# A change to a kernel

A Trainium2 kernel in raw Bass. Each change is traced through the code before it is run; then its result is given, and at the end why.

## The inputs

From the reference program:

~~~python
D_MODEL = 1024
BATCH = 1
SEQ = 512
DEPTH = 2
N_A_LAYERS = DEPTH // 2
N_B_LAYERS = DEPTH - N_A_LAYERS
HEAD_DIM = 64
EPS = 1e-6
ROPE_THETA = 10000.0
MLSTM_HEADS = 4
MLSTM_DV = (3 * D_MODEL // 4) // MLSTM_HEADS
MLSTM_DQK = MLSTM_DV // 2
MLSTM_QK_W = MLSTM_HEADS * MLSTM_DQK
MLSTM_V_W = MLSTM_HEADS * MLSTM_DV
MLSTM_CHUNK = 64
GATE_SOFTCAP = 15.0
M_INIT = -1e30
SWA_Q_HEADS = (3 * D_MODEL // 4) // HEAD_DIM
SWA_KV_HEADS = 4
SWA_Q_W = SWA_Q_HEADS * HEAD_DIM
SWA_KV_W = SWA_KV_HEADS * HEAD_DIM
SWA_WINDOW = 128
MEM_TOKENS = 256
MEM_HEADS = 4
MEM_HEAD_DIM = (D_MODEL // 4) // MEM_HEADS
MEM_W = MEM_HEADS * MEM_HEAD_DIM
A_IN_W = 2 * MLSTM_QK_W + 2 * MLSTM_V_W + 2 * MLSTM_HEADS + MEM_W
B_IN_W = SWA_Q_W + MEM_W
MIX_W = MLSTM_V_W + MEM_W
D_FF = ((8 * D_MODEL // 3 + 255) // 256) * 256
CHUNK = 64
Q_BLOCK = 128
N_MIXERS = 2
HEAD_DIM_2 = 128
N_MEM = 256
MEM_WIDTH = MEM_HEADS * HEAD_DIM_2
MIX_WIDTH = 2 * D_MODEL
CONV_WIDTH = MIX_WIDTH - MEM_WIDTH
def setup_inputs(seed=0):
    out = dict(first_inputs(seed))
    for name, value in second_inputs(seed + 1).items():
        if name != "x":
            out[name + "_2"] = value
    return out
def setup_inputs(seed=0):
    import zlib
    import numpy as np
    out = dict(_drawn_inputs(seed))
    spreads = {}
    factors = {'sinks_b': 6.921,
     'mem_ln_g_2': 7.032,
     'mem_ln_b_2': 8.0,
     'a_conv_b_2': 8.0,
     'a_ln_g_2': 6.067,
     'a_ln_b_2': 8.0,
     'a_post_b_2': 3.908,
     'b_w_mkv_2': 4.938,
     'b_post_b_2': 5.681}
    for name, (base, spread) in spreads.items():
        noise = np.random.default_rng([zlib.crc32(name.encode()), seed]).standard_normal(out[name].shape)
        drawn = base * np.exp(spread * noise) if base else spread * noise
        out[name] = __import__('jax').numpy.asarray(drawn.astype(out[name].dtype))
    for name, factor in factors.items():
        out[name] = (out[name] * factor).astype(out[name].dtype)
    return out
~~~

## The kernel

This version passes the check below. Parts that the changes do not touch are left out, as marked.

~~~python
import math
import numpy as np
import concourse.bass as bass
from concourse import mybir
F32 = mybir.dt.float32
F32R = mybir.dt.float32r
I32 = mybir.dt.int32
ALU = mybir.AluOpType
AF = mybir.ActivationFunctionType
AX = mybir.AxisListType
P = 128
D = 1024
KB = D // P
SEQ = 512
NT = SEQ // P
MEMT = 2
# ... lines 17 to 20 left out
UNIT = 2048
LH, LQK, LV = 4, 96, 192
A_IN = 2 * LH * LQK + 2 * LH * LV + 2 * LH + 256
A_CHUNK = A_IN // 6
# ... lines 25 to 29 left out
SH, SKV, HD = 12, 4, 64
DFF = 2816
FB = DFF // P
CONVW, TAPS = 1536, 31
CB = CONVW // P
AH = 12
# ... lines 36 to 38 left out
ALPHA = 4.0 ** 0.25
GC_MEM, GC_LNG, GC_LNB = (0, 8), 16, 24
# ... lines 41 to 51 stand in the diff
K_ID, K_ONE = 0, 128
K_BLOCK = 256
K_TRI, K_SWA, K_CAUS, K_INV = K_BLOCK, K_BLOCK + 128, K_BLOCK + 384, K_BLOCK + 896
K_END_1 = K_INV + 32
K_ADM, K_DIST, K_SLOPE = K_BLOCK, K_BLOCK + 512, K_BLOCK + 1024
N_CONST = K_SLOPE + AH
# ... lines 58 to 80 left out
A_SLOTS = [("a_glu", 0), ("a_glu", 1), ("a_glu", 2), ("a_glu", 10), ("a_glu", 3), ("a_mem_q", 0), ("a_glu", 4),
# ... lines 82 to 94 left out
ORDERED = unit_order()
U = {key: at for at, key in enumerate(ORDERED)}
# ... lines 97 to 107 left out
    def mark(self, *event, by=1):
        self.n += by
        if event:
            assert event not in self.table, event
            self.table[event] = self.name, self.n
        return self.sem, by
# ... lines 114 to 117 left out
        self.engine, self.tallies, self.covered = engine, tallies, {}
    def wait_ge(self, name, value):
        if value > self.covered.get(name, 0):
            self.covered[name] = value
            self.engine.wait_ge(self.tallies[name].sem, value)
# ... lines 123 to 129 left out
def build(nc, x_in, mem_in, mem2_in, pos_in, cols_in, rows_in, const_in, weights_in, out, known):
# ... lines 131 to 135 left out
    def after(*event):
        return known["events"][event] if known else ("loaded", 1)
    loaded, pooled, stored = tally("loaded"), tally("pool_loads"), tally("stored")
    parked_keys, parked_values = tally("parked_keys"), tally("parked_values")
# ... lines 140 to 142 left out
    hi, lo, used = tally("split_hi"), tally("split_lo"), tally("unit_used")
    T, A, V, G = tally("group_full"), tally("act_done"), tally("dve_done"), tally("pool_done")
    PE, ACT, DVE, POOL, SP = (Waits(e, tallies) for e in (pe, act, dve, pool, sp))
    mem_park = nc.dram_tensor("mem_park", (2, P, 2048), F32, kind="Internal").ap()
    at = [16512]
    def place(name, shape, dtype=F32, offset=None):
        size = 4 * int(np.prod(shape[1:]))
        if offset is None:
            offset, at[0] = at[0], at[0] + (size + 31) // 32 * 32
        return nc.alloc_sbuf_tensor_at(name, shape, dtype, offset=offset)
    const = place("const", [P, N_CONST])
    cols = place("cols", [P, N_COLS])
    row_a = place("row_a", [P, D])
    row_b = place("row_b", [P, D])
# ... lines 157 to 161 left out
    x_root = small[:, 0:4]
    small_rows = place("small_rows", [P, 32])
    x_res = place("x_res", [P, NT, D])
    x_base = at[0]
    XH = place("XH", [P, KB, SEQ], F32R)
    XL = place("XL", [P, KB, SEQ], F32R)
    RAW = [place(f"RAW{j}", [P, UNIT]) for j in range(2)]
    WH = [place(f"WH{j}", [P, UNIT], F32R) for j in range(2)]
    WL = [place(f"WL{j}", [P, UNIT], F32R) for j in range(2)]
    big = at[0]
# ... lines 172 to 174 left out
    T_buf = [place(f"T{j}", [P, SEQ], offset=x_base + 8192 + 2048 * j) for j in range(4)]
    S_lstm = [place(f"Sl{j}", [P, SEQ], offset=big + 4 * (j * A_IN + COL_MQ)) for j in range(4)]
    T_lstm = [place(f"Tl{j}", [P, SEQ], offset=big + 4 * (j * A_IN + COL_MQ) + 2048)[:, :] for j in range(4)]
    T_lstm += [row_b[:, 0:SEQ], row_b[:, SEQ:2 * SEQ]]
    c_row = place("c_row", [P, LH, SEQ], offset=big + 82048)
    diag = place("diag", [P, LH, SEQ], offset=big + 61568)
# ... lines 181 to 196 stand in the diff
    m2_parts = [place(f"m2_{part}", [P, KB, MEM], F32R, offset=o) for part, o in (("high", big + 16384), ("low", big + 77952))]
    scr2 = [place(f"scr2_{j}", [P, MEM], offset=big + 86144 + 1024 * j) for j in range(2)]
# ... lines 199 to 205 left out
    q_tok = place("q_tok", [P, NT, D], offset=big)
    kv_tok = place("kv_tok", [P, NT, 2 * SKV * HD], offset=big + 32768)
# ... lines 208 to 210 left out
    Y = place("Y", [P, MIXB, SEQ], offset=big)
# ... lines 212 to 245 left out
    ident = const[:, K_ID:K_ID + P]
    ones = const[:, K_ONE:K_ONE + P]
    def col(base, k):
        return cols[:, base + k:base + k + 1]
# ... lines 250 to 252 left out
    def take_bank(ring, *group):
        first, count = {"product": (0, 4), "spare": (4, 4), "all": (0, 8), "beside": (0, 2), "six": (2, 6), "five": (3, 5), "third": (2, 1), "fourth": (3, 1), "jobs": (6, 2), "sums": (7, 1)}[ring]
        b = first + turn.get(ring, 0) % count
        turn[ring] = turn.get(ring, 0) + 1
        if b in held:
            PE.wait_ge(*after("emptied", *held[b]))
        held[b] = group
        banks_of[group] = b
        return bank[b]
    def bank_of(*group):
        return bank[known["banks"][group] if known else 0]
    split, lowered, lowered_pool = [0], [0], [U[A_SLOTS[2]]]
    def load_units_sp():
        for u in range(2, N_UNITS):
            SP.wait_ge("split_lo", u - 1)
# ... lines 268 to 273 stand in the diff
            return
# ... lines 275 to 281 stand in the diff
        POOL.wait_ge("split_hi", u + 1)
        pool.tensor_tensor(WL[j][:, :], RAW[j][:, :], WH[j][:, :].bitcast(F32), ALU.subtract).then_inc(*lo.mark())
    def lower_dve():
        u, j = lowered[0], lowered[0] % 2
# ... lines 286 to 291 stand in the diff
        u, j = split[0], split[0] % 2
        s = slice(q * UNIT // 4, (q + 1) * UNIT // 4)
# ... lines 294 to 296 left out
        last = q == 3
        part = act.activation(WH[j][:, s], RAW[j][:, s], AF.Copy)
        part.then_inc(*(hi.mark() if last else A.mark("quarter", u, q)))
        split[0] += last
    def lower_quarter_dve(q):
        u, j = lowered[0], lowered[0] % 2
        s = slice(q * UNIT // 4, (q + 1) * UNIT // 4)
        last = q == 3
# ... lines 305 to 312 left out
        pe.matmul(ps, ah, bh, start=first, stop=False)
        pe.matmul(ps, ah, bl, start=False, stop=False)
        return pe.matmul(ps, al, bh, start=False, stop=last)
    FEATURE_STEPS = 18
    def feature_step_pe(k, u, n=SEQ, widths=(P, P), first=0, source=None, half=None,
# ... lines 318 to 320 left out
        if half is not None:
            n, first, at = SEQ // 2, SEQ // 2 * half, SEQ // 2 * half
# ... lines 323 to 338 left out
    def chunk_tile_pe(u, group, t, k0, n, k_blocks, tokens, per_unit=4, first=0, ring="product", last=False):
        ks, j = range(k0, min(k0 + per_unit, k_blocks)), u % 2
        if k0 == 0:
            take_bank(ring, *group, t)
        ps = bank[banks_of[(*group, t)]]
        for kb in ks:
            th, tl, k = tokens(kb)
            tt = slice(first + t * P, first + (t + 1) * P)
            s = slice((kb - k0) * n, (kb - k0 + 1) * n)
            mm = three_passes(ps[:, 0:n], th[:, k, tt], tl[:, k, tt], WH[j][:, s], WL[j][:, s],
                              kb == 0, kb == k_blocks - 1)
        if ks[-1] == k_blocks - 1:
            mm.then_inc(*(used if last else T).mark("full", *group, t))
        elif last:
            mm.then_inc(*used.mark())
    def chunk_unit_pe(u, group, k0, n, k_blocks, tiles, tokens, per_unit=4, first=0, ready=None, ring="product"):
# ... lines 355 to 360 left out
    def chunk_pe(u, group, n, k_blocks, tiles, tokens, per_unit=4, first=0, ready=None):
        for i, k0 in enumerate(range(0, k_blocks, per_unit)):
            chunk_unit_pe(u + i, group, k0, n, k_blocks, tiles, tokens, per_unit, first, ready)
    def from_x(kb):
        return XH, XL, kb
    def from_y(kb):
        return Y_high, Y_low, Y_ORDER[kb]
    def from_blocks(kb):
# ... lines 369 to 382 stand in the diff
                act.activation(ps, ps, AF.Square, scale=1.0 / 32, accum_out=sums(t)).then_inc(
                    *A.mark("emptied", *group, t))
        split_act()
    def chunk_out_dve(units=1):
        for _ in range(units):
            lower_dve()
    def first_loads_sp():
        sp.dma_start(mem_tok[0][:, :, :], mem_in[0].rearrange("(t p) d -> p t d", p=P)).then_inc(*mem_there.mark("mem", by=16))
        sp.dma_start(const[:, 0:K_END_1], const_in[:, 0:K_END_1]).then_inc(*loaded.mark(by=16))
        sp.dma_start(cols[:, :], cols_in).then_inc(*loaded.mark(by=16))
        sp.dma_start(pos[:, :], pos_in).then_inc(*loaded.mark("constants", by=16))
        for j in range(2):
            sp.dma_start(RAW[j][:, :], weights_in[j]).then_inc(*raw[j].mark("unit", j, by=16))
# ... lines 396 to 404 left out
    def load_row_pool(which, start, name, n=D):
        dst, there = {"a": (row_a, in_row_a), "b": (row_b, in_row_b)}[which]
        src = rows_in[start:start + n].rearrange("(a n) -> a n", a=1).partition_broadcast(P)
        pool.dma_start(dst[:, 0:n], src).then_inc(*there.mark("row", name, by=16))
    def root_pool(v, eps, name):
        pool.tensor_tensor(v, v, eps[:, 0:v.shape[-1]] if known else eps, ALU.add).then_inc(*G.mark())
        POOL.wait_ge(*G.so_far())
        pool.tensor_tensor(v, v, minus_half[:, 0:v.shape[-1]] if known else v, ALU.pow).then_inc(*G.mark("root", *name))
    def inverse_root_dve(v, eps, name):
        dve.tensor_scalar(v, v, eps, None, ALU.add).then_inc(*V.mark("spread", *name))
        DVE.wait_ge(*after("root", *name))
# ... lines 416 to 422 stand in the diff
            ps = take_bank(ring, *name, t, half)
            for q in range(4):
                kb = 4 * half + q
                mm = pe.transpose(ps[:, q * P:(q + 1) * P], src[:, t, kb * P:(kb + 1) * P], ident)
            mm.then_inc(*T.mark("full", *name, t, half))
    def parts_of_tile_act(name, t, high=None, halves=range(2)):
        high = XH if high is None else high
        for half in halves:
            ACT.wait_ge(*after("full", *name, t, half))
            act.activation(high[:, 4 * half:4 * half + 4, t * P:(t + 1) * P],
                           bank_of(*name, t, half)[:, :].rearrange("p (q n) -> p q n", q=4),
                           AF.Copy).then_inc(*A.mark("high", *name, t, half))
    def parts_of_tile_dve(name, t, parts=None, halves=range(2)):
        high, low = parts or (XH, XL)
        for half in halves:
            DVE.wait_ge(*after("high", *name, t, half))
            s = slice(4 * half, 4 * half + 4), slice(t * P, (t + 1) * P)
            dve.tensor_tensor(low[:, s[0], s[1]], bank_of(*name, t, half)[:, :].rearrange("p (q n) -> p q n", q=4),
                              high[:, s[0], s[1]].bitcast(F32), ALU.subtract).then_inc(*V.mark("emptied", *name, t, half))
    def last_mix(t):
        return mix_last[:, t, :]
# ... lines 444 to 450 stand in the diff
                       accum_out=mix_squares[:, c + 2 * t:c + 2 * t + 1]).then_inc(*A.mark("mix_squared", *group, t))
    def mix_scaled_dve(group, c, t, mix):
        DVE.wait_ge(*after("mix_squared", *group, t))
        dve.tensor_tensor(mix(t), bank_of(*group, t)[:, :], row_a[:, 512 * c:512 * c + 512], ALU.mult).then_inc(
            *V.mark("emptied", *group, t))
# ... lines 456 to 459 left out
    def updated_dve(name, t, mixes):
        DVE.wait_ge(*after("root", "mix", *name, t))
# ... lines 462 to 465 left out
    def x_sum_dve(name, t):
        DVE.wait_ge(*after("squared", *name, t))
        dve.tensor_scalar(x_root[:, t:t + 1], x_root[:, t:t + 1], EPS, None, ALU.add).then_inc(*V.mark("x_sum", *name, t))
    def power_pool(v, event, name):
        POOL.wait_ge(*after(*event))
        pool.tensor_tensor(v, v, minus_half[:, 0:1], ALU.pow).then_inc(*G.mark("root", *name))
    def tail_pe(name, group, u, k0, k_blocks, tokens, pre):
        for t, b in TAIL:
            if t == 0:
                PE.wait_ge("split_lo", u + b + 1)
            if (t, b) == (3, 1):
                turn_normed_pe(name, 0, pre)
# ... lines 478 to 485 stand in the diff
            feature_step_pe(k, u, half=0)
        turn_normed_pe(name, 2, pre)
        for k in range(FEATURE_STEPS):
            if k == KB:
                turn_normed_pe(name, 3, pre)
            feature_step_pe(k, u + 1, half=0)
        PE.wait_ge(*after("emptied", *name, NT - 1, 1))
# ... lines 493 to 499 stand in the diff
            squares_act(name, t, True)
# ... lines 501 to 546 stand in the diff
            root_pool(x_root[:, t:t + 1], rms_eps, ("x", *name, t))
# ... lines 548 to 560 stand in the diff
        for kb in blocks:
            ps = take_bank("spare", name, kb)
            for t in range(MEMT):
                mm = pe.transpose(ps[:, t * P:(t + 1) * P], src[:, t, kb * P:(kb + 1) * P], ident)
            mm.then_inc(*T.mark("full", name, kb))
    def turn_memory_act(name, g, first, blocks=range(KB)):
        for kb in blocks:
            ACT.wait_ge(*after("full", name, kb))
            act.activation(XH[:, kb, first:first + MEM], bank_of(name, kb)[:, 0:MEM], AF.Copy,
                           scale=col(g, kb)).then_inc(*A.mark("high", name, kb))
    def turn_memory_dve(name, g, first):
        for kb in range(KB):
# ... lines 573 to 576 left out
    def turn_memory2_pe():
        PE.wait_ge(*after("m2_scaled"))
        for pair in range(KB // 2):
            ps = take_bank("spare", "m2", pair)
            for q in range(2 * MEMT):
                half, t = divmod(q, MEMT)
# ... lines 583 to 588 left out
        for kb in range(KB):
# ... lines 590 to 594 left out
        for kb in range(KB):
# ... lines 596 to 614 left out
    def memory_keys_pe():
# ... lines 616 to 619 left out
        for layer in range(2):
            PE.wait_ge(*after("emptied", f"m1_{layer}", KB - 1))
            features_pe(M1 + 2 * layer, n=MEM, first=MEM * layer)
            if layer == 0:
# ... lines 624 to 630 stand in the diff
            *A.mark("m1_squared"))
# ... lines 632 to 645 left out
        parts_of_tile_act(("n0",), 0)
        parts_of_tile_act(("n0",), 1)
# ... lines 648 to 650 left out
        parts_of_tile_act(("n0",), 2)
        parts_of_tile_act(("n0",), 3)
        rotary_act()
    def memory_keys_dve():
        m1 = mem_tok[0]
        DVE.wait_ge(*after("mem"))
        dve.tensor_tensor_reduce(row_b[:, :], m1[:, 0, :], m1[:, 0, :], 1.0 / D, 0.0, ALU.mult, ALU.add,
                                 small[:, 0:1]).then_inc(*V.mark("m1_squares"))
# ... lines 659 to 665 left out
        turn_memory_dve("m1_0", GC_MEM[0], 0)
# ... lines 667 to 679 stand in the diff
        rotary_dve()
    def memory2_dve():
        m2 = mem_tok[1]
        DVE.wait_ge(*after("mem2"))
        for t in range(MEMT):
            layer_norm_stats_dve(m2[:, t, :], t)
            dve.tensor_scalar(m2[:, t, :], m2[:, t, :], small[:, 100 + 2 * t:101 + 2 * t],
                              small[:, 101 + 2 * t:102 + 2 * t], ALU.subtract, ALU.mult).then_inc(
# ... lines 688 to 695 stand in the diff
        pool.dma_start(mem_tok[1][:, :, :], mem2_in[0].rearrange("(t p) d -> p t d", p=P)).then_inc(
            *mem2_there.mark("mem2", by=16))
# ... lines 698 to 756 left out
            chunk_tile_pe(U["in_a", 0], ("in_a", 0), t, 0, A_CHUNK, KB, from_x, last=t == NT - 1)
# ... lines 758 to 773 left out
    def in_a_out_act(i):
        for t in range(NT):
# ... lines 776 to 783 stand in the diff
            if i == 3:
# ... lines 785 to 848 left out
        ps = take_bank("spare", "log_sums")
# ... lines 850 to 861 left out
        act.activation(gates, gates, AF.Tanh, scale=1.0 / SOFTCAP).then_inc(*A.mark())
# ... lines 863 to 894 left out
    TURN_STEPS = {PER_TILE * t + 12 + 2 * half: (t, half) for t in range(NT) for half in range(2)}
    def S_of(i, w, layer=0):
        return (S_buf if layer else S_lstm)[i % 4][:, 0:w]
    def T_of(i, w, layer=0):
# ... lines 899 to 904 left out
        u, kb = U["in_a", 2 * LAST + b], 4 * b + q
# ... lines 906 to 910 left out
        mm = three_passes(bank[banks_of["in_a", LAST, t]][:, 0:A_CHUNK], XH[:, kb, tt], XL[:, kb, tt], WH[u % 2][:, s],
                          WL[u % 2][:, s], kb == 0, kb == KB - 1)
# ... lines 913 to 922 left out
        u, kb = U["out", 0, b], 4 * b + q
# ... lines 924 to 985 left out
    def turn_scores_pe(name, S, w, ring="all"):
        ps = take_bank(ring, "turn", *name)
# ... lines 988 to 1081 left out
    def memory_job_act(stage, i, k, layer, turned_before=()):
# ... lines 1083 to 1102 left out
            dve.tensor_scalar(mixed[:, t, 768 + h * 64:832 + h * 64], bank_of("mem_out", layer, k)[:, 0:64], stat(4, i),
                              None, ALU.mult).then_inc(*V.mark("emptied", "mem_out", layer, k))
    head_squares = small[:, 64:80]
    def head_square_act(j):
# ... lines 1107 to 1110 left out
        act.activation(squares_junk[j % 2][:, :], mixed[:, t, h * LV:(h + 1) * LV], AF.Square, scale=LV ** -0.5,
                       accum_out=head_squares[:, j:j + 1]).then_inc(*A.mark("head_squared", j))
    def head_norm_pool():
        for j in range(LH * NT):
            mean_square = head_squares[:, j:j + 1]
            POOL.wait_ge(*after("head_squared", j))
            pool.tensor_scalar(mean_square, mean_square, EPS, None, ALU.add).then_inc(*G.mark())
            POOL.wait_ge(*G.so_far())
            pool.tensor_tensor(mean_square, mean_square, minus_half[:, 0:1], ALU.pow).then_inc(*G.mark("head_root", j))
    def head_norm_dve(j):
        t, h = divmod(j, LH)
        s = slice(h * LV, (h + 1) * LV)
        DVE.wait_ge(*after("head_root", j))
        DVE.wait_ge(*after("head_factor", t))
        dve.scalar_tensor_tensor(out=mixed[:, t, s], in0=mixed[:, t, s], scalar=head_squares[:, j:j + 1],
# ... lines 1126 to 1132 stand in the diff
        head_norm_pool()
    def turn_mixed_pe(layer, ready):
        for event in ready:
            PE.wait_ge(*after(*event))
        for kb in range(KB):
            ps = take_bank("spare", "mixed", layer, kb)
            for t in range(NT):
                mm = pe.transpose(ps[:, t * P:(t + 1) * P], mixed[:, t, kb * P:(kb + 1) * P], ident)
            mm.then_inc(*T.mark("full", "mixed", layer, kb))
    def turn_mixed_act(layer):
        for kb in range(KB):
# ... lines 1144 to 1146 left out
        for kb in range(KB):
# ... lines 1148 to 1152 left out
    def out_first_pe(layer, ready=()):
# ... lines 1154 to 1157 left out
        else:
            PE.wait_ge("split_lo", U["out", 0, 1] + 1)
            for t, b in LATE_TILE:
                PE.wait_ge(*after("emptied", "mixed", 0, t, 1))
                chunk_tile_pe(U["out", 0, b], ("out", 0, 0), t, 4 * b, 512, KB, from_x, ring="fourth",
                              last=t == NT - 1)
        tail_pe(("n1", layer), ("out", layer, 1), U["out", layer, 2], 0, KB, from_x, True)
        head_pe(("n1", layer), U["ffn_in", layer, 0], True)
    def out_first_act(layer):
# ... lines 1167 to 1172 left out
        tail_act(("n1", layer), ("out", layer, 1), True)
    def out_first_dve(layer):
        if layer:
            turn_mixed_dve(layer)
        lower_dve()
        DVE.wait_ge(*after("row", f"mix_post{layer}"))
# ... lines 1179 to 1198 stand in the diff
            if i >= 2:
                ACT.wait_ge(*after("hidden", layer, i - 2))
            act.activation(silu[i % 2], bank_of(u, 0)[:, :], AF.Silu).then_inc(*A.mark("emptied", u, 0))
            ACT.wait_ge(*after("emptied", u, 1))
            act.activation(HH[:, i, :], silu[i % 2], AF.Copy).then_inc(*A.mark("hidden_high", layer, i))
            split_act()
        for _ in range(5):
            split_act()
        for t in range(NT):
# ... lines 1208 to 1215 stand in the diff
            DVE.wait_ge(*after("full", u, 1))
            dve.tensor_tensor(silu[i % 2], silu[i % 2], bank_of(u, 1)[:, :], ALU.mult).then_inc(*V.mark("emptied", u, 1))
            DVE.wait_ge(*after("hidden_high", layer, i))
            dve.tensor_tensor(HL[:, i, :], silu[i % 2], HH[:, i, :].bitcast(F32), ALU.subtract).then_inc(
                *V.mark("hidden", layer, i))
            lower_dve()
        for _ in range(5):
            lower_dve()
        DVE.wait_ge(*after("row", f"ffn_post{layer}"))
        for t in range(NT):
# ... lines 1226 to 1270 stand in the diff
                PE.wait_ge(*after("rotated", "k"))
                turn_all_pe("kT", kv_tok, range(2))
                turn_memory2_pe()
    def turn_all_pe(name, src, blocks, ring="spare"):
        for c in blocks:
# ... lines 1276 to 1278 left out
            mm.then_inc(*T.mark("full", name, c))
    def turn_all_act(name, blocks, dst):
        for c in blocks:
            ACT.wait_ge(*after("full", name, c))
            act.activation(dst[:, c, :], bank_of(name, c)[:, :], AF.Copy).then_inc(*A.mark("emptied", name, c))
    def in_b_act():
# ... lines 1285 to 1309 stand in the diff
        for b in range(2):
            DVE.wait_ge(*after("emptied", "kT", b))
# ... lines 1312 to 1317 left out
        chunk_out_dve(units=2)
    def rotate_dve(buf, heads, group, first, name, tiles=range(NT), scratch=0):
        for t in tiles:
            DVE.wait_ge(*after("emptied", *group, t))
# ... lines 1322 to 1350 left out
    for e, (layer, unit, k) in enumerate(BESIDE):
# ... lines 1352 to 1362 left out
        layer, unit, k = BESIDE[e]
# ... lines 1364 to 1384 left out
        layer, unit, k = BESIDE[e]
# ... lines 1386 to 1404 left out
        for layer in range(2):
# ... lines 1406 to 1453 left out
        keys = kT if h % 2 == g % 2 else kT_swapped
        if (t, h) == (0, 2 * LATE_BLOCKS[0]):
            PE.wait_ge(*after("emptied", "qT", LATE_BLOCKS[-1]))
        ps = take_bank("six", "swa", i - 16)
# ... lines 1458 to 1479 left out
    def sliding_dve():
        for n, step in enumerate(SLIDE_ORDER):
# ... lines 1482 to 1505 left out
                beside_dve(other)
# ... lines 1507 to 1513 stand in the diff
    JOB_DELAYS = (1, 3, 4, 5)
# ... lines 1515 to 1522 left out
    def second_memory_job(layer, t, h, S_ring, T_ring, i):
        kv = kv2[layer]
        return dict(query=Y[:, AH + h, t * P:(t + 1) * P], keys=kv[:, h * MEM:(h + 1) * MEM], width=MEM,
                    value=lambda c: kv[:, 1024 + 512 * c + h * P:1024 + 512 * c + (h + 1) * P], S=S_ring[i % len(S_ring)],
                    T=T_ring[i % len(T_ring)], out=Y[:, AH + h, t * P:(t + 1) * P], bias=None, rings=(len(S_ring), len(T_ring)))
# ... lines 1528 to 1547 left out
        S = job["S"][:, 0:w]
# ... lines 1549 to 1571 left out
        S = job["S"][:, 0:w]
# ... lines 1573 to 1594 left out
            dve.scalar_tensor_tensor(out=job["S"][:, 0:job["width"]], in0=dist, scalar=slope, in1=chosen, op0=ALU.mult,
                                     op1=ALU.add).then_inc(*V.mark("bias", name, i))
# ... lines 1597 to 1638 left out
        for row in rows:
# ... lines 1640 to 1725 left out
    def copy_features_act(u, dst, func=AF.Copy, widths=(P, P)):
# ... lines 1727 to 1805 left out
        dve.tensor_tensor(conv_in[c][:, PAD:PAD + SEQ], glu_buffer(c), bank_of(u, 0)[:, :], ALU.mult).then_inc(*V.mark("emptied", u, 0))
# ... lines 1807 to 1819 left out
        key, taps, jobs = A_SLOTS[s - 1], taps_in(s), jobs_in(s)
# ... lines 1821 to 1917 left out
        for c, (dst, w) in enumerate(targets):
# ... lines 1919 to 1938 left out
        ps = take_bank("spare", "values")
# ... lines 1940 to 1942 left out
        ps = take_bank("spare", "wi")
# ... lines 1944 to 2177 left out
        for first in range(0, NT, 2):
# ... lines 2179 to 2182 left out
    def last_pool():
        for i in range(16 * NT - 4, 16 * NT):
            POOL.wait_ge(*after("full", "out", "dsa", i))
# ... lines 2186 to 2192 left out
    def program_pe():
        memory_keys_pe()
# ... lines 2195 to 2205 stand in the diff
        gate_b_pe()
        last_pe()
    def program_act():
        memory_keys_act()
# ... lines 2210 to 2220 stand in the diff
        gate_b_act()
        last_act()
    def program_dve():
        memory_keys_dve()
# ... lines 2225 to 2235 stand in the diff
        gate_b_dve()
        last_dve()
    def program_pool():
# ... lines 2239 to 2250 stand in the diff
    program_sp()
    program_pe()
# ... lines 2253 to 2256 left out
def pack_weights(a):
    units = {}
# ... lines 2259 to 2262 left out
        units[key] = np.zeros((P, UNIT), np.float32)
        units[key][:, :flat.shape[1]] = flat
    def token_chunks(names, w, n, per_unit=4):
        r = rows_of(w)
        parts = [(c, k) for c in range(0, w.shape[1], n) for k in range(0, r.shape[1], per_unit)]
# ... lines 2268 to 2286 left out
    for layer in range(2):
        feature_blocks([("mem_kv", layer, 0)], a["w_mem_kv"][layer], run(0, 2))
        token_chunks([("mem_kv", layer, 1)], a["w_mem_kv"][layer][:, 256:], 256, per_unit=8)
    for layer, w in enumerate((a["a_w_mkv_2"][0], a["b_w_mkv_2"][0])):
# ... lines 2291 to 2296 left out
    for layer in range(2):
# ... lines 2298 to 2318 left out
def kernel(**inputs):
# ... lines 2320 to 2322 left out
    def by_feature(v):
        return v.reshape(-1, P).T
# ... lines 2325 to 2335 stand in the diff
        "positions": np.ascontiguousarray(a["positions"].reshape(NT, P).T),
        "cols": np.ascontiguousarray(cols), "rows": rows, "constants": constants(),
# ... lines 2338 to 2347 left out
~~~

## The check

Each version is built for the chip and then run in the instruction-level simulator with its race detector on. The run must end, and the outputs must be finite and agree with the reference within bounds. A version can fail by a data race, a semaphore race, a deadlock, NaN or inf, wrong values, a read of memory that it has not written, or a refusal by the build. The simulator fills memory that was never written with NaN and refuses most reads of bytes that still belong to an earlier tile. The race detector takes semaphore waits and drains, with what follows from them, as order. Queue order serves between TensorE's matmuls and transposes, except in the row-tile case below; on another engine it does not order a compute instruction's write after an earlier compute instruction's read, whatever the distance. It also counts as data races, when nothing orders them, two engines on one PSUM bank and 32-partition quadrant, reads included; two matmuls from different row tiles of one tiling mode into one bank and quadrant; and two Pool instructions in which different Q7 cores both read or both write the same 16 partitions, the cores being counted from each operand's start partition. A wait on an engine's compute instruction covers its earlier compute instructions. Most reads of SBUF or PSUM bytes last written under another tensor's name are refused, padding included.

## Change 1, to the kernel above

~~~diff
--- before.py
+++ after.py
@@ -41,11 +41,13 @@
 GC_TAP = 32
 GC_CB = GC_TAP + CB * TAPS
 GC_CG, GC_CBETA = GC_CB + CB, GC_CB + 2 * CB
-N_COLS = GC_CB + 3 * CB
+GC_MIXPRE = GC_CB + 3 * CB, GC_CB + 3 * CB + 8
+GC_FFNPRE = GC_CB + 3 * CB + 16, GC_CB + 3 * CB + 24
+GC_KV = GC_CB + 3 * CB + 32
+N_COLS = GC_KV + 8
 R_MIXPOST, R_FFNPOST = (0, 2048), (1024, 3072)
 R_APG, R_APB, R_BPG, R_BPB = 4096, 5120, 6144, 7168
-R_MIXPRE, R_FFNPRE, R_KV = (8192, 9216), (10240, 11264), 12288
-R_MLSTM = 13312
+R_MLSTM = 8192
 R_GATE = R_MLSTM + LH * LV
 R_SINK = R_GATE + 2 * LH
 N_ROWS = R_SINK + SH
@@ -181,16 +183,17 @@
     scr = place("scr", [P, 176], offset=big + 94336)
     squares_junk = [place(f"squares_junk{j}", [P, LV], offset=big + 95040 + 768 * j) for j in range(2)]
     angles = place("angles", [P, 384], offset=big + 32768)
-    mix_ffn = place("mix_ffn", [P, NT, 512], offset=x_base + 24576)
     HH = place("HH", [P, FB, SEQ], F32R, offset=big)
     HL = place("HL", [P, FB, SEQ], F32R, offset=big + FB * SEQ * 4)
     xn = place("xn", [P, NT, D], offset=big + 45056)
     xn_first = place("xn_first", [P, NT, D], offset=big + 73728)
     mix_last = place("mix_last", [P, NT, 512], offset=big)
     mix_out = place("mix_out", [P, NT, 512], offset=big + 8192)
-    mix_late = [place("mix_late", [P, 2, 512], offset=big + 2 * FB * SEQ * 4), row_b[:, :].rearrange("p (t d) -> p t d", t=2)]
-    KVH = place("KVH", [P, KB, SEQ], F32R, offset=big + 16384)
-    KVL = place("KVL", [P, KB, SEQ], F32R, offset=big + 61440)
+    mix_ffn = [[const[:, K_CAUS:K_CAUS + 512], place("mix_ffn0", [P, 512], offset=big + 94336)[:, :],
+                row_b[:, 0:512], row_b[:, 512:1024]],
+               [place(f"mix_ffn1_{t}", [P, 512], offset=big + 2 * FB * SEQ * 4 + 2048 * t)[:, :] for t in range(2)]
+               + [row_b[:, 0:512], row_b[:, 512:1024]]]
+    root_diag = [row_b[:, t * P:(t + 1) * P] for t in range(NT)]
     proj = place("proj", [P, NT, A_IN], offset=big)
     mem_kv1 = [place("mem_kv1_0", [P, 2, 2, 256], offset=big + 41088),
                place("mem_kv1_1", [P, 2, 2, 256], offset=big + 90240)]
@@ -268,6 +271,12 @@
             sp.dma_start(RAW[u % 2][:, :], weights_in[u]).then_inc(*raw[u % 2].mark("unit", u, by=16))
     def unit_there(u):
         return raw[u % 2].name, 16 * (u // 2 + 1)
+    def gained_blocks(u):
+        matrix, *layer, i = ORDERED[u]
+        n, base, first = {"in_a": (A_CHUNK, GC_MIXPRE[0], 4 * (i % 2)), "kv": (512, GC_KV, 4 * (i % 2)),
+                          "in_b": (512, GC_MIXPRE[1], 4 * (i % 2)),
+                          "ffn_in": (256, GC_FFNPRE[layer[0] if layer else 0], 0)}.get(matrix, (0, 0, 0))
+        return [(slice(q * n, (q + 1) * n), col(base, first + q)) for q in range(KB if n == 256 else 4)] if n else []
     def split_act():
         u, j = split[0], split[0] % 2
         if u >= N_UNITS:
@@ -275,7 +284,12 @@
         split[0] += 1
         ACT.wait_ge(*unit_there(u))
         ACT.wait_ge("unit_used", u - 1)
-        act.activation(WH[j][:, :], RAW[j][:, :], AF.Copy).then_inc(*hi.mark())
+        blocks = gained_blocks(u)
+        for q, (s, gain) in enumerate(blocks):
+            act.activation(WH[j][:, s], RAW[j][:, s], AF.Copy, scale=gain).then_inc(
+                *(hi.mark() if q == len(blocks) - 1 else A.mark("block", u, q)))
+        if not blocks:
+            act.activation(WH[j][:, :], RAW[j][:, :], AF.Copy).then_inc(*hi.mark())
     def lower_pool():
         u, j = lowered_pool[0], lowered_pool[0] % 2
         lowered_pool[0] += 1
@@ -286,6 +300,14 @@
         if u >= N_UNITS:
             return
         lowered[0] += 1
+        blocks = gained_blocks(u)
+        for q, (s, gain) in enumerate(blocks):
+            last = q == len(blocks) - 1
+            DVE.wait_ge(*(("split_hi", u + 1) if last else after("block", u, q)))
+            dve.scalar_tensor_tensor(out=WL[j][:, s], in0=RAW[j][:, s], scalar=gain, in1=WH[j][:, s].bitcast(F32),
+                                     op0=ALU.mult, op1=ALU.subtract).then_inc(*(lo.mark() if last else V.mark()))
+        if blocks:
+            return
         DVE.wait_ge("split_hi", u + 1)
         dve.tensor_tensor(WL[j][:, :], RAW[j][:, :], WH[j][:, :].bitcast(F32), ALU.subtract).then_inc(*lo.mark())
     def split_quarter_act(q):
@@ -369,14 +391,14 @@
         return Y_high, Y_low, kb
     def from_h(kb):
         return HH, HL, kb
-    def chunk_out_act(group, tiles, dst, sums=None, units=1):
+    def chunk_out_act(group, tiles, dst, sums=None, units=1, scale=lambda t: 1.0):
         for _ in range(units - 1):
             split_act()
         for t in range(tiles):
             ACT.wait_ge(*after("full", *group, t))
             ps = bank_of(*group, t)[:, 0:dst(t).shape[-1]] if known else bank[0]
             if sums is None:
-                act.activation(dst(t), ps, AF.Copy).then_inc(*A.mark("emptied", *group, t))
+                act.activation(dst(t), ps, AF.Copy, scale=scale(t)).then_inc(*A.mark("emptied", *group, t))
             else:
                 act.activation(dst(t), ps, AF.Copy).then_inc(*A.mark())
                 ACT.wait_ge(*A.so_far())
@@ -416,7 +438,7 @@
     def inverse_root_pool(v, name):
         POOL.wait_ge(*after("spread", *name))
         pool.tensor_tensor(v, v, minus_half[:, 0:v.shape[-1]] if known else v, ALU.pow).then_inc(*G.mark("root", *name))
-    def normed_rows(name):
+    def squares_of(name):
         return xn_first if name == ("n0",) else xn
     def turn_tile_pe(name, src, t, ring="spare", halves=range(2)):
         for half in halves:
@@ -444,7 +466,7 @@
     def out_mix(t):
         return mix_out[:, t, :]
     def ffn_mix(layer):
-        return lambda t: mix_late[t // 2][:, t % 2, :] if layer else mix_ffn[:, t, :]
+        return lambda t: mix_ffn[layer][t]
     def mix_squares_act(group, c, t, mix):
         ACT.wait_ge(*after("full", *group, t))
         act.activation(mix(t), bank_of(*group, t)[:, :], AF.Square, scale=1.0 / 32,
@@ -478,8 +500,16 @@
             chunk_tile_pe(u + b, group, t, k0 + 4 * b, 512, k_blocks, tokens, last=t == NT - 1)
         turn_normed_pe(name, 1, pre)
     def turn_normed_pe(name, t, pre):
-        PE.wait_ge(*after("normed" if pre else "updated", *name, t))
-        turn_tile_pe(name, normed_rows(name) if pre else x_res, t)
+        PE.wait_ge(*after("root_diag" if pre else "updated", *name, t))
+        if not pre:
+            turn_tile_pe(name, x_res, t)
+            return
+        for half in range(2):
+            ps = take_bank("spare", *name, t, half)
+            for q in range(4):
+                kb = 4 * half + q
+                mm = pe.matmul(ps[:, q * P:(q + 1) * P], x_res[:, t, kb * P:(kb + 1) * P], root_diag[t], start=True, stop=True)
+            mm.then_inc(*T.mark("full", *name, t, half))
     def head_pe(name, u, pre):
         PE.wait_ge(*after("emptied", *name, 1, 1))
         for k in range(FEATURE_STEPS):
@@ -493,7 +523,7 @@
         for b in range(2):
             for k in range(FEATURE_STEPS):
                 feature_step_pe(k, u + b, half=1)
-    def tail_act(name, group, pre, high=None):
+    def tail_act(name, group, pre, rooted=False):
         for t in range(2):
             mix_squares_act(group, 1, t, last_mix)
         for t in range(2 if pre else 0):
@@ -501,46 +531,54 @@
         split_act()
         for t in range(2):
             mix_squares_act(group, 1, 2 + t, last_mix)
-            parts_of_tile_act(name, t, high)
+            parts_of_tile_act(name, t)
         split_act()
+        for t in range(2 if rooted else 0):
+            squares_act(name, t, True)
         for t in range(2, NT if pre else 2):
             squares_act(name, t, True)
         for t in range(2, NT):
-            parts_of_tile_act(name, t, high)
-    def tail_dve(name, group, mixes, row, parts=None):
+            parts_of_tile_act(name, t)
+        for t in range(2, NT if rooted else 2):
+            squares_act(name, t, True)
+    def tail_dve(name, group, mixes, pre, rooted=False):
         for t in range(2):
             mix_scaled_dve(group, 1, t, last_mix)
             mix_sum_dve(name, t)
         for t in range(2):
             updated_dve(name, t, mixes)
-        if row:
+        if pre:
             for t in range(2):
                 x_sum_dve(name, t)
             for t in range(2):
-                normed_dve(name, t, row)
+                root_diag_dve(name, t)
         for t in range(2):
             mix_scaled_dve(group, 1, 2 + t, last_mix)
             mix_sum_dve(name, 2 + t)
             if t == 0:
                 lower_dve()
-            parts_of_tile_dve(name, t, parts)
+            parts_of_tile_dve(name, t)
         for t in range(2, NT):
             updated_dve(name, t, mixes)
-        if row:
+        if pre:
             for t in range(2, NT):
                 x_sum_dve(name, t)
         lower_dve()
-        if row:
+        if pre:
             for t in range(2, NT):
-                normed_dve(name, t, row)
+                root_diag_dve(name, t)
         for t in range(2, NT):
-            parts_of_tile_dve(name, t, parts)
-    def tail_pool(name, pre):
+            parts_of_tile_dve(name, t)
+        for t in range(NT if rooted else 0):
+            x_sum_dve(name, t)
+    def tail_pool(name, pre, rooted=False):
         for first in range(0, NT, 2):
             for t in range(first, first + 2):
                 power_pool(mix_root[:, t:t + 1], ("mix_sum", *name, t), ("mix", *name, t))
             for t in range(first, first + 2 if pre else first):
                 power_pool(x_root[:, t:t + 1], ("x_sum", *name, t), ("x", *name, t))
+        for t in range(NT if rooted else 0):
+            power_pool(x_root[:, t:t + 1], ("x_sum", *name, t), ("x", *name, t))
     def norm_pool(name):
         for t in range(NT):
             POOL.wait_ge(*after("squared", *name, t))
@@ -548,13 +586,11 @@
     def squares_act(name, t, update):
         if update:
             ACT.wait_ge(*after("updated", *name, t))
-        act.activation(normed_rows(name)[:, t, :], x_res[:, t, :], AF.Square, scale=1.0 / 32, accum_out=x_root[:, t:t + 1]).then_inc(
+        act.activation(squares_of(name)[:, t, :], x_res[:, t, :], AF.Square, scale=1.0 / 32, accum_out=x_root[:, t:t + 1]).then_inc(
             *A.mark("squared", *name, t))
-    def normed_dve(name, t, row):
-        DVE.wait_ge(*after("row", row))
+    def root_diag_dve(name, t):
         DVE.wait_ge(*after("root", "x", *name, t))
-        dve.scalar_tensor_tensor(out=normed_rows(name)[:, t, :], in0=x_res[:, t, :], scalar=x_root[:, t:t + 1], in1=row_b[:, :],
-                                 op0=ALU.mult, op1=ALU.mult).then_inc(*V.mark("normed", *name, t))
+        dve.tensor_scalar(root_diag[t], ident, x_root[:, t:t + 1], None, ALU.mult).then_inc(*V.mark("root_diag", *name, t))
     def parts_there_pe(name):
         PE.wait_ge(*after("emptied", *name, NT - 1, 1))
     def turn_memory_pe(name, src, blocks=range(KB)):
@@ -624,7 +660,8 @@
                 turn_memory_pe("m1_1", mem_tok[0], range(KB // 2, KB))
             chunk_pe(M1 + 2 * layer + 1, ("mem_v", layer), 256, KB, MEMT, from_x, per_unit=KB, first=MEM * layer)
             for t in range(2 * layer, 2 * layer + 2):
-                turn_normed_pe(("n0",), t, True)
+                PE.wait_ge(*after("x"))
+                turn_tile_pe(("n0",), x_res, t)
     def memory_keys_act():
         ACT.wait_ge(*after("mem"))
         act.activation(row_a[:, :], mem_tok[0][:, 1, :], AF.Square, scale=1.0 / 32, accum_out=small[:, 1:2]).then_inc(
@@ -667,13 +704,8 @@
         lower_dve()
         lower_dve()
         turn_memory_dve("m1_1", GC_MEM[1], MEM)
-        DVE.wait_ge(*after("x"))
-        for t in range(2):
-            normed_dve(("n0",), t, "mix_pre0")
         for layer in range(2):
             lower_dve()
-            for t in range(2, NT if layer == 0 else 2):
-                normed_dve(("n0",), t, "mix_pre0")
             for t in range(2 * layer, 2 * layer + 2):
                 parts_of_tile_dve(("n0",), t)
             lower_dve()
@@ -688,8 +720,6 @@
                 *(V.mark("m2_scaled") if t else V.mark()))
     def memory_keys_pool():
         inverse_root_pool(small[:, 0:MEMT], ("m1",))
-        POOL.wait_ge(*after("m1_squares"))
-        load_row_pool("b", R_MIXPRE[0], "mix_pre0")
         norm_pool(("n0",))
     def load_memory2_pool():
         POOL.wait_ge(*after("full", "ffn_out", 0, 1, NT - 1))
@@ -776,8 +806,9 @@
             in_a_tile_act(i, t)
     def in_a_tile_act(i, t):
         ACT.wait_ge(*after("full", "in_a", i, t))
-        act.activation(proj[:, t, i * A_CHUNK:(i + 1) * A_CHUNK], bank_of("in_a", i, t)[:, 0:A_CHUNK], AF.Copy).then_inc(
-            *A.mark("emptied", "in_a", i, t))
+        ACT.wait_ge(*after("root", "x", "n0", t))
+        act.activation(proj[:, t, i * A_CHUNK:(i + 1) * A_CHUNK], bank_of("in_a", i, t)[:, 0:A_CHUNK], AF.Copy,
+                       scale=x_root[:, t:t + 1]).then_inc(*A.mark("emptied", "in_a", i, t))
     def in_a_act():
         for i in range(LAST):
             split_act()
@@ -1126,7 +1157,7 @@
                                  in1=proj[:, t, COL_O + h * LV:COL_O + (h + 1) * LV], op0=ALU.mult,
                                  op1=ALU.mult).then_inc(*V.mark("head_normed", j))
     def mlstm_pool():
-        POOL.wait_ge(*after("normed", "n0", NT - 1))
+        POOL.wait_ge(*after("m1_squares"))
         load_row_pool("b", R_MLSTM, "mlstm", LH * LV)
         POOL.wait_ge(*after("m1_squared"))
         load_row_pool("a", R_MIXPOST[0], "mix_post0")
@@ -1179,20 +1210,20 @@
         for t in range(NT):
             mix_scaled_dve(("out", layer, 0), 0, t, out_mix)
         lower_dve()
-        tail_dve(("n1", layer), ("out", layer, 1), (out_mix, last_mix), f"ffn_pre{layer}")
-    def out_first_pool(layer, row_free):
-        POOL.wait_ge(*after(*row_free))
-        load_row_pool("b", R_FFNPRE[layer], f"ffn_pre{layer}")
+        tail_dve(("n1", layer), ("out", layer, 1), (out_mix, last_mix), True)
+    def out_first_pool(layer):
         tail_pool(("n1", layer), True)
-    def feed_forward_pe(layer, pre):
+    def feed_forward_pe(layer):
         for i in range(2, FB):
             features_pe(U["ffn_in", layer, i])
         PE.wait_ge(*after("hidden", layer, FB - 1))
         chunk_pe(U["ffn_out", layer, 0], ("ffn_out", layer, 0), 512, FB, NT, from_h)
         for i in range(4):
             chunk_unit_pe(U["ffn_out", layer, 6 + i], ("ffn_out", layer, 1), 4 * i, 512, FB, NT, from_h)
-        tail_pe(("n2", layer), ("ffn_out", layer, 1), U["ffn_out", layer, 10], 16, FB, from_h, pre)
-    def feed_forward_act(layer, pre):
+        tail_pe(("n2", layer), ("ffn_out", layer, 1), U["ffn_out", layer, 10], 16, FB, from_h, False)
+    def feed_forward_act(layer):
+        if layer:
+            ACT.wait_ge(*after("park", 1, "keys"))
         for i in range(FB):
             u = U["ffn_in", layer, i]
             ACT.wait_ge(*after("full", u, 0))
@@ -1208,8 +1239,10 @@
             mix_squares_act(("ffn_out", layer, 0), 0, t, ffn_mix(layer))
         for _ in range(5):
             split_act()
-        tail_act(("n2", layer), ("ffn_out", layer, 1), pre, KVH if pre else XH)
-    def feed_forward_dve(layer, row):
+        tail_act(("n2", layer), ("ffn_out", layer, 1), False, layer == 0)
+    def feed_forward_dve(layer):
+        if layer:
+            DVE.wait_ge(*after("park", 1, "values"))
         for i in range(FB):
             u = U["ffn_in", layer, i]
             DVE.wait_ge(*after("emptied", u, 0))
@@ -1226,45 +1259,27 @@
             mix_scaled_dve(("ffn_out", layer, 0), 0, t, ffn_mix(layer))
         for _ in range(5):
             lower_dve()
-        tail_dve(("n2", layer), ("ffn_out", layer, 1), (ffn_mix(layer), last_mix), row, (KVH, KVL) if row else None)
-    def feed_forward_pool(layer, pre):
+        tail_dve(("n2", layer), ("ffn_out", layer, 1), (ffn_mix(layer), last_mix), False, layer == 0)
+    def feed_forward_pool(layer):
         POOL.wait_ge(*after("emptied", "out", layer, 1, NT - 1))
         load_row_pool("a", R_FFNPOST[layer], f"ffn_post{layer}")
-        if pre:
-            POOL.wait_ge(*after("hidden", layer, FB - 1))
-            load_row_pool("b", R_KV, "kv")
-        tail_pool(("n2", layer), pre)
-    def second_norm_row_pool():
-        POOL.wait_ge(*after("emptied", "ffn_out", 0, 1, NT - 1))
-        load_row_pool("a", R_MIXPRE[1], "mix_pre1")
-        load_memory2_pool()
-    N2, N3 = ("n2", 0), ("n3",)
-    def from_kv(kb):
-        return KVH, KVL, kb
+        tail_pool(("n2", layer), False, layer == 0)
+    N2 = ("n2", 0)
     def kv_tile_pe(t, b):
-        chunk_tile_pe(U["kv", b], ("kv",), t, 4 * b, 512, KB, from_kv, last=t == NT - 1)
+        chunk_tile_pe(U["kv", b], ("kv",), t, 4 * b, 512, KB, from_x, last=t == NT - 1)
     def in_b_pe():
         PE.wait_ge("split_lo", U["kv", 0] + 1)
-        PE.wait_ge(*after("emptied", *N2, 0, 1))
-        kv_tile_pe(0, 0)
+        for t in range(2):
+            PE.wait_ge(*after("emptied", *N2, t, 1))
+            kv_tile_pe(t, 0)
         PE.wait_ge("split_lo", U["kv", 1] + 1)
-        kv_tile_pe(0, 1)
-        PE.wait_ge(*after("emptied", *N2, 1, 1))
-        kv_tile_pe(1, 0)
-        turn_normed_pe(N2, 2, True)
-        kv_tile_pe(1, 1)
-        turn_normed_pe(N2, 3, True)
-        PE.wait_ge(*after("emptied", *N2, 2, 1))
-        kv_tile_pe(2, 0)
-        turn_normed_pe(N3, 0, True)
-        PE.wait_ge(*after("emptied", *N2, 3, 1))
-        kv_tile_pe(3, 0)
-        turn_normed_pe(N3, 1, True)
-        kv_tile_pe(2, 1)
-        turn_normed_pe(N3, 2, True)
-        kv_tile_pe(3, 1)
-        turn_normed_pe(N3, 3, True)
-        parts_there_pe(N3)
+        for t in range(2):
+            kv_tile_pe(t, 1)
+            turn_normed_pe(N2, 2 + t, False)
+        for b in range(2):
+            for t in range(2, NT):
+                PE.wait_ge(*after("emptied", *N2, t, 1))
+                kv_tile_pe(t, b)
         for c in range(2):
             chunk_pe(U["in_b", 2 * c], ("q", c), 512, KB, NT, from_x)
             if c == 0:
@@ -1285,25 +1300,18 @@
         for first in range(0, NT, 2):
             for t in range(first, first + 2):
                 ACT.wait_ge(*after("full", "kv", t))
-                act.activation(kv_tok[:, t, :], bank_of("kv", t)[:, :], AF.Copy).then_inc(*A.mark("emptied", "kv", t))
+                ACT.wait_ge(*after("root", "x", *N2, t))
+                act.activation(kv_tok[:, t, :], bank_of("kv", t)[:, :], AF.Copy, scale=x_root[:, t:t + 1]).then_inc(
+                    *A.mark("emptied", "kv", t))
             split_act()
-            for t in range(first, first + 2):
-                parts_of_tile_act(N3, t)
         for c in range(2):
-            chunk_out_act(("q", c), NT, lambda t: q_tok[:, t, 512 * c:512 * c + 512], units=2)
+            chunk_out_act(("q", c), NT, lambda t: q_tok[:, t, 512 * c:512 * c + 512], units=2,
+                          scale=lambda t: x_root[:, t:t + 1])
             if c == 0:
                 turn_all_act("kT", range(2), kT)
                 turn_memory2_act()
     def in_b_dve():
-        DVE.wait_ge(*after("row", "mix_pre1"))
-        for t in range(NT):
-            DVE.wait_ge(*after("full", *N2, t, 1))
-            dve.scalar_tensor_tensor(out=xn[:, t, :], in0=x_res[:, t, :], scalar=x_root[:, t:t + 1], in1=row_a[:, :],
-                                     op0=ALU.mult, op1=ALU.mult).then_inc(*V.mark("normed", *N3, t))
-        for first in range(0, NT, 2):
-            lower_dve()
-            for t in range(first, first + 2):
-                parts_of_tile_dve(N3, t)
+        chunk_out_dve(units=2)
         rotate_dve(kv_tok, SKV, ("kv",), 0, "k")
         memory2_dve()
         chunk_out_dve(units=2)
@@ -1507,7 +1515,7 @@
             if n % 3 == 2 and n < 12:
                 rotate_dve(q_tok, SH - KB, ("q", 1), KB, ("q", 1), range(n // 3, n // 3 + 1), LATE_BLOCKS[0])
     def sliding_pool():
-        POOL.wait_ge(*after("normed", *N3, NT - 1))
+        POOL.wait_ge(*after("emptied", "ffn_out", 0, 1, NT - 1))
         load_row_pool("a", R_MIXPOST[1], "mix_post1")
         memory2_pool()
         park_pool()
@@ -2195,11 +2203,11 @@
         in_a_pe()
         mlstm_pe()
         out_first_pe(0)
-        feed_forward_pe(0, True)
+        feed_forward_pe(0)
         in_b_pe()
         sliding_pe()
         out_first_pe(1, [("emptied", "swa_out", 47)])
-        feed_forward_pe(1, False)
+        feed_forward_pe(1)
         conv_pe()
         index_pe()
         select_pe()
@@ -2210,11 +2218,11 @@
         in_a_act()
         mlstm_act()
         out_first_act(0)
-        feed_forward_act(0, True)
+        feed_forward_act(0)
         in_b_act()
         sliding_act()
         out_first_act(1)
-        feed_forward_act(1, False)
+        feed_forward_act(1)
         conv_act()
         index_act()
         select_act()
@@ -2225,11 +2233,11 @@
         in_a_dve()
         mlstm_dve()
         out_first_dve(0)
-        feed_forward_dve(0, "kv")
+        feed_forward_dve(0)
         in_b_dve()
         sliding_dve()
         out_first_dve(1)
-        feed_forward_dve(1, None)
+        feed_forward_dve(1)
         conv_dve()
         index_dve()
         select_dve()
@@ -2239,12 +2247,12 @@
         first_loads_pool()
         memory_keys_pool()
         mlstm_pool()
-        out_first_pool(0, ("full", "mem_out", 0, 15))
-        feed_forward_pool(0, True)
-        second_norm_row_pool()
+        out_first_pool(0)
+        feed_forward_pool(0)
+        load_memory2_pool()
         sliding_pool()
-        out_first_pool(1, ("normed", "n3", NT - 1))
-        feed_forward_pool(1, False)
+        out_first_pool(1)
+        feed_forward_pool(1)
         conv_pool()
         select_pool()
         last_pool()
@@ -2325,11 +2333,12 @@
     taps = a["a_conv_w_2"][0].reshape(TAPS, CB, P).transpose(2, 1, 0).reshape(P, CB * TAPS)
     cols = np.concatenate(
         [by_feature(v) for v in (a["g_mem"][0], a["g_mem"][1], a["mem_ln_g_2"], a["mem_ln_b_2"])]
-        + [taps] + [by_feature(v) for v in (a["a_conv_b_2"][0], a["a_ln_g_2"][0], a["a_ln_b_2"][0])], axis=1)
+        + [taps] + [by_feature(v) for v in (a["a_conv_b_2"][0], a["a_ln_g_2"][0], a["a_ln_b_2"][0],
+                                             a["g_mix_pre"][0], a["g_mix_pre"][1], a["g_ffn_pre"][0], a["g_ffn_pre"][1],
+                                             a["g_kv"])], axis=1)
     rows = np.concatenate(
         [a["g_mix_post"][0], a["g_ffn_post"][0], a["g_mix_post"][1], a["g_ffn_post"][1],
          a["a_post_g_2"][0], a["a_post_b_2"][0], a["b_post_g_2"][0], a["b_post_b_2"][0],
-         a["g_mix_pre"][0], a["g_mix_pre"][1], a["g_ffn_pre"][0], a["g_ffn_pre"][1], a["g_kv"],
          a["g_mlstm_out"][0], a["b_gates_a"][0], a["sinks_b"][0]])
     arrays = {
         "x": a["x"], "mem": a["mem"], "mem_2": a["mem_2"],
~~~

### Trace

1. The hunks in order.
- Constants: the pre-norm gains move from `rows` to `cols`; `R_MLSTM` becomes 8192.
- Placement: `mix_late`, `KVH`, `KVL` go; `mix_ffn` becomes slices of `const`, `row_b` and new tensors; `root_diag` is four slices of `row_b`.
- `gained_blocks`, `split_act`, `lower_dve`: weights are scaled per block, with new `block` marks.
- `chunk_out_act` takes a scale; `normed_rows` is renamed; `ffn_mix` indexes the list.
- `turn_normed_pe`: fp32 matmuls against `root_diag` into "spare" banks.
- `tail_*`: a `rooted` path; `root_diag_dve` replaces `normed_dve`.
- Memory phase: raw `x_res` is transposed; the `mix_pre0` load goes.
- `in_a_tile_act`, `in_b_act`: copies scaled by `x_root`.
- `mlstm_pool`, `sliding_pool`: waits move; three row loads go.
- `feed_forward_*`: new `park` waits; `in_b_pe` is reordered and N3 goes.
- Host packing follows.

2. Indices. `GC_CB + 3*CB` is 32+372+36 = 440. The host appends mix_pre 0 and 1, ffn_pre 0 and 1, kv, eight columns each: 440, 448, 456, 464, 472, and `N_COLS` is 480. Rows: eight of 1024 give 8192 for `g_mlstm_out`. Both agree.

3. Gains. `A_CHUNK` is 2568/6 = 428, so four blocks cover 0:1712, and `chunk_tile_pe` reads `(kb - k0) * n` within that. For `ffn_in`, eight blocks of 256 fill 2048; whether the unit is k-block major is set in lines left out. `ORDERED[u]` unpacks: ("in_a", i) gives an empty `layer`, and ("ffn_in", layer, i) gives 0 or 1. The key ("out", 0, b) also indexes `GC_FFNPRE` within range. Do the quarter and Pool split paths skip the gain? They do not call `gained_blocks`; `lowered_pool` starts at `U[A_SLOTS[2]]`, an ungained unit. Which units the quarter path takes is in lines left out; the printed neighbours name `U["out", 0, b]`.

4. Split ordering. For unit u, ACT waits `unit_there(u)` and `unit_used` u−1, then writes disjoint blocks of `WH[j]`. DVE waits `block` u,q for q = 0..2 and `split_hi` u+1 for the last. SP reloads `RAW` after `split_lo`, marked on the last block, which covers the earlier ones. Is `cols` loaded before the first gain is read? `turn_memory_act` and `turn_memory_dve` read `cols` earlier on the same engines, so the wait precedes. Operands are SBUF from partition 0.

5. n0. PE waits `after("x")`, then transposes `x_res`. The removed `normed_dve` loop drops DVE's waits on "x", the row and the roots; `parts_of_tile_dve` waits on "high", which follows "x". `in_a_tile_act` waits "root","x","n0",t, marked by `root_pool`, which waits on "squared" and stands on Pool behind `inverse_root_pool`'s wait on "spread","m1". No cycle arises.

6. The `mlstm` load into `row_b` waits "m1_squares", the DVE write of `row_b`. With `mix_pre0` gone, no other printed access lies between. That wait closes it.

7. `root_diag` at n1, layer 0. The removed load waited ("full","mem_out",0,15) before overwriting `row_b`, where `T_lstm` and the mLSTM gain row live. Now `root_diag_dve(name, 0)` writes `row_b[:, 0:128]` after "root","x". That follows `x_sum`, "squared", "updated", `mix_sum`, "mix_squared" and "full" of ("out",0,1,0). That matmul is a later TensorE instruction than the mLSTM's reads of `T_lstm`. DVE's own gain-row reads are covered because the chain passes through the later DVE mark `x_sum` and returns by a wait. The write is ordered.

8. The diagonal matmul. With `x_res[:, t, kb]` stationary, out[m, n] = x[n, m]·root[n], the normed transpose. Four matmuls share one bank, each with start and stop. The Trainium skill, PSUM — Partial Sum Buffer, states that a first matmul clears written-bits and not data, so disjoint single groups keep their columns. Both operands are fp32, 128 by 128, with output in PSUM. `dve.tensor_scalar(root_diag[t], ident, ...)` is all SBUF.

9. Layer 0 mixes. `mix_squares_act` writes `const[:, 640:1152]`, exactly the K_CAUS range up to `K_INV` = 1152. Is that block read afterwards? The sliding layer's `K_SWA` is 384:640, and `K_INV` lies above, both untouched. The uses of `K_CAUS` are in lines left out. The later reload of the second constant block is also left out. `mix_ffn0` spans big+94336 to 96384, over `scr` and `squares_junk` (ending 95040+1536 = 96576), clear of `HL` (ending 90112) and `mem_kv1_1` (90240+4096 = 94336). Does `rotate_dve` later read `scr` bytes now owned by `mix_ffn0`? Its `scratch` argument points to written-first use; the body is left out. Tiles 2 and 3 overwrite `row_b` after "full" of `ffn_out`, later on TensorE than the `root_diag` matmuls.

10. Rooted tail. ACT order: mix squares 0,1; split; mix square 2, parts 0, mix square 3, parts 1; split; squares 0,1; parts 2,3; squares 2,3. Squares wait "updated". Parts 2 needs `turn_normed_pe(N2, 2, False)`, after `kv_tile_pe(0, 1)`, which needs `split_lo` for kv 1. DVE issues that `lower_dve` after `updated_dve` 2,3 and before parts 2,3, and ACT's second split precedes the squares. That split needs `unit_used` for unit `ffn_out` 11, marked at the last `TAIL` tile before `turn_normed_pe(name, 1)`. The chain runs forward.

11. kv banks. Tiles 0..3 take four "product" banks held by `ffn_out` tiles, emptied by `mix_scaled_dve` earlier in the tail. `last` falls on tile 3 of b=0 and b=1, the final reader of each unit. Pool's roots follow `x_sum`, after DVE parts 3, which need nothing from `in_b_act`. `XH` is overwritten after TensorE's `ffn_in` reads through "full" of the turn. The squares' junk goes to `xn` (big+45056..61440, over `HL`) after "updated", which follows the tile's last matmul; tiles 0,1 square after mix square 3, so all `HL` reads are done. `load_memory2_pool` now follows the roots, hence the last squares. `x_root` rewrites follow ACT's earlier reads through "updated".

12. Layer 1. `root_diag` is rewritten after DVE's `updated_dve` reads of `row_b`, ordered as in step 7. Does `memory2_pool` load `row_b`, and are its readers done? The body is left out; `sliding_pool` calls it before `out_first_pool(1)`. `mix_ffn1_0` and `_1` span big+90112..94208, the range of the old `mix_late`. The added `park` waits replace order that came through the removed Pool load after `park_pool`; they guard `HH` and `HL`. The marks are in lines left out. `sliding_pool` loads `row_a` after its last printed reader, "emptied" of ("ffn_out",0,1,3).

13. Weighing. No printed line gives a certain fault. Possible ones, by order met: an unseen quarter split of a gained unit, a later read of `K_CAUS` or `scr`, an unseen `row_b` access. The riskiest new access is the DVE write of `root_diag` into `row_b`, closed by `DVE.wait_ge(*after("root", "x", *name, t))`. The forecast is a pass.

Verdict before the run: it passes the check (chance of passing: 62 in 100).

### Result

The version passed the check.

## Why change 1 passed

A near version failed with a data race:

~~~text
RaceCondition: Single-core race (core 0)
WRITE(HH_87) without proper synchronization with prior op READ(m2_keys_103) that updates parked_keys to 32, but this WRITE only waited on parked_keys >= 16. The prior op is SDMA packets on SWDGE queue 0 (qPoolDynamic) engines 0,1,2,3,4,5,6,7,8,9,10,11,12,13,14,15 (#8 on engine 0).
Prior Instruction I-18471 :  PL DMACopy wait:S[act_done]>=688 out=[dt.float32@mem_park_set+262144:[[2048, 128], [1, 1024]]] in=[dt.float32@m2_keys_103_set:[[1024, 128], [1, 1024]]] queue=qPoolDynamic mode=Copy oob_is_err=True cce_op=AluOpType.bypass single_packet=False ant_dge_precooked=False  update:S[parked_keys]+=16
[cut]
~~~

From that version to this one:

~~~diff
--- before.py
+++ after.py
@@ -1223,4 +1223,6 @@
         tail_pe(("n2", layer), ("ffn_out", layer, 1), U["ffn_out", layer, 10], 16, FB, from_h, False)
     def feed_forward_act(layer):
+        if layer:
+            ACT.wait_ge(*after("park", 1, "keys"))
         for i in range(FB):
             u = U["ffn_in", layer, i]
@@ -1240,4 +1242,6 @@
         tail_act(("n2", layer), ("ffn_out", layer, 1), False, layer == 0)
     def feed_forward_dve(layer):
+        if layer:
+            DVE.wait_ge(*after("park", 1, "values"))
         for i in range(FB):
             u = U["ffn_in", layer, i]
~~~

The weakest place is layer 1's feed-forward. `HH` starts at `big`, and the message shows that it overlaps `m2_keys`, whose placement is not printed. A Pool DMA copies `m2_keys` to `mem_park`. Its offset 262144 is 128 × 2048, which is layer 1's half, and its completion takes `parked_keys` from 16 to 32.

The near version wrote `HH` having waited only for 16, so the DMA could still be reading those bytes. The writer is likely `act.activation(HH[:, i, :], silu[i % 2], AF.Copy)`; the message as cut does not print it.

The deciding rule is in the message: the write must be synchronized with the completion of the DMA that reads its bytes, which here `parked_keys` at 32 shows. The Trainium skill, DMA: Bandwidth & Descriptors, agrees that only the full increment marks a finished transfer. `ACT.wait_ge(*after("park", 1, "keys"))` supplies that order.

The `HH` write also stands in the original kernel. There the order likely came through the `ffn_pre1` row load, issued on Pool after `park_pool` and awaited in `normed_dve`; the change removes both. The body of `park_pool` is left out.

`DVE.wait_ge(*after("park", 1, "values"))` likely guards `HL` in the same way; dropping it alone was not run. The pass settles nothing about the chip.

The trace in hindsight. Step 12 decided it: it tied the `park` waits to the removed Pool load and named `HH` and `HL`, although the marks and the overlap were unseen. Step 4 was false in one count: waits on `block` u,q for q = 0..2 hold for four-block units only, and an `ffn_in` unit has eight blocks, so DVE waits for q = 0..6. Step 3 cited only `U["out", 0, b]` as a neighbour of the quarter path, although `U["in_a", 2 * LAST + b]`, a gained unit, is printed there too. Step 13 ranked the `root_diag` write as riskiest, while the near run failed at the `HH` write.

Steps 3, 4, 9, 10 and 12 rested on left-out lines: the quarter split, the wait on `cols`, the uses of `K_CAUS` and `scr`, `TAIL`, and `memory2_pool`. Step 9's reading of `scratch` was a guess. For the simulator, the pass bounds those doubts: no lost gain or overwritten `K_CAUS` value took the outputs out of bounds, no read of `scr` was refused, and no `row_b` access raced.

To carry over. When a change removes a DMA load and the wait on it, list the earlier DMAs issued from that engine whose source bytes are later overwritten under another tensor's name. Check that each such write is still ordered after that DMA's completion, as here by a wait for its full semaphore count.
